# A change to a kernel

A Trainium2 kernel in raw Bass. Each change is traced through the code before it is run; then its result is given, and at the end why.

## The inputs

From the reference program:

~~~python
D_MODEL = 1024
BATCH = 1
SEQ = 1024
DEPTH = 2
N_MIXERS = 2
EPS = 1e-6
A_HEADS = 8
A_HEAD_DIM = D_MODEL // A_HEADS
A_KEY_DIM = A_HEADS * A_HEAD_DIM
A_VAL_DIM = A_HEADS * A_HEAD_DIM
A_QKV_DIM = 2 * A_KEY_DIM + A_VAL_DIM
A_IN_DIM = A_QKV_DIM + A_VAL_DIM + 2 * A_HEADS
CONV_WIDTH = 4
CHUNK = 64
B_HEADS = 8
B_HEAD_DIM = D_MODEL // B_HEADS
B_WIDTH = B_HEADS * B_HEAD_DIM
B_IN_DIM = 4 * B_WIDTH
Q_BLOCK = 128
N_A_LAYERS = (DEPTH + 1) // 2
N_B_LAYERS = DEPTH // 2
kernel_name = 'hybrid_gated_deltanet_stick_breaking'
_drawn_inputs = setup_inputs
def setup_inputs(seed: int = 0) -> dict:
    key = jax.random.key(seed)
    ks = jax.random.split(key, 14)
    f32 = jnp.float32
    x = jax.random.normal(ks[0], (BATCH, SEQ, D_MODEL), f32)
    norm_w = 1.0 + 0.02 * jax.random.normal(ks[1], (DEPTH, D_MODEL), f32)
    a_w_in = jax.random.normal(ks[2], (N_A_LAYERS, D_MODEL, A_IN_DIM), f32) * D_MODEL ** -0.5
    a_conv_w = jax.random.normal(ks[3], (N_A_LAYERS, CONV_WIDTH, A_QKV_DIM), f32) * CONV_WIDTH ** -0.5
    a_a_log = jnp.log(jax.random.uniform(ks[4], (N_A_LAYERS, A_HEADS), f32, 1.0, 16.0))
    dt = jnp.exp(jax.random.uniform(ks[5], (N_A_LAYERS, A_HEADS), f32, np.log(1e-3), np.log(1e-1)))
    a_dt_bias = dt + jnp.log(-jnp.expm1(-dt))
    a_o_norm = 1.0 + 0.02 * jax.random.normal(ks[6], (N_A_LAYERS, A_HEAD_DIM), f32)
    a_w_out = jax.random.normal(ks[7], (N_A_LAYERS, A_VAL_DIM, D_MODEL), f32) * A_VAL_DIM ** -0.5
    b_w_in = jax.random.normal(ks[8], (N_B_LAYERS, D_MODEL, B_IN_DIM), f32) * D_MODEL ** -0.5
    b_w_out = jax.random.normal(ks[9], (N_B_LAYERS, B_WIDTH, D_MODEL), f32) * B_WIDTH ** -0.5
    final_norm_w = 1.0 + 0.02 * jax.random.normal(ks[10], (D_MODEL,), f32)
    return {'x': x, 'norm_w': norm_w, 'a_w_in': a_w_in, 'a_conv_w': a_conv_w, 'a_a_log': a_a_log,
            'a_dt_bias': a_dt_bias, 'a_o_norm': a_o_norm, 'a_w_out': a_w_out,
            'b_w_in': b_w_in, 'b_w_out': b_w_out, 'final_norm_w': final_norm_w}
def setup_inputs(seed=0):
    import zlib
    import numpy as np
    out = dict(_drawn_inputs(seed))
    spreads = {}
    factors = {}
    for name, (base, spread) in spreads.items():
        noise = np.random.default_rng([zlib.crc32(name.encode()), seed]).standard_normal(out[name].shape)
        drawn = base * np.exp(spread * noise) if base else spread * noise
        out[name] = __import__('jax').numpy.asarray(drawn.astype(out[name].dtype))
    for name, factor in factors.items():
        out[name] = (out[name] * factor).astype(out[name].dtype)
    return out
~~~

## The kernel

This version passes the check below. Parts that the changes do not touch are left out, as marked.

~~~python
from contextlib import ExitStack
from math import log
import concourse.bass as bass
from concourse import mybir
ALU = mybir.AluOpType
ACT = mybir.ActivationFunctionType
F32 = mybir.dt.float32
F32R = mybir.dt.float32r
P = 128
D = 1024
T = 1024
KB = D // P
NC = T // P
# ... lines 14 to 47 left out
def build(nc, x, norm_w, a_w_in, a_conv_w, a_a_log, a_dt_bias, a_o_norm, a_w_out,
          b_w_in, b_w_out, final_norm_w, out):
    V, A, G, PE = nc.vector, nc.scalar, nc.gpsimd, nc.tensor
# ... lines 51 to 59 left out
    with ExitStack() as ctx:
# ... lines 61 to 64 left out
        psum = ctx.enter_context(nc.psum_tensor("psum", [P, 8, HALF], F32))
        u_hi = sb("u_hi", [P, KB, T], F32R)
# ... lines 67 to 69 left out
        u_lo = sb("u_lo", [P, KB, T], F32R)
# ... lines 71 to 78 left out
        w_hi = sb("w_hi", [P, 2, KB, P], F32R)
        w_lo = sb("w_lo", [P, 2, KB, P], F32R)
# ... lines 81 to 90 left out
        def xT(cb):
            return home[:, cb, :] if cb < HOME else late[:, cb - HOME, :]
# ... lines 93 to 135 left out
        after = sb("after", [P, P], F32R, delta_mem)
# ... lines 137 to 182 left out
        hi_done, lo_done = sem("hi_done"), sem("lo_done")
        proj_ready, proj_taken = sem("proj_ready"), sem("proj_taken")
# ... lines 185 to 232 left out
        inv_up = [sig(f"inv_up{g}", LEVELS - 1) for g in range(2)]
        small_const = sem("small_const")
        ks_ready = sig("ks_ready", NC - 1)
        rhs_done = sig("rhs_done", NC - 1)
        vn_ready = sig("vn_ready", NC)
        vn_done = sig("vn_done", NC)
        su_ready = sig("su_ready", NC - 1)
        state_done = sig("state_done", NC - 1)
        o_ready = sig("o_ready", 2)
        osq_done = sig("osq_done", 2)
        o_copied = sig("o_copied", 2)
        osum_ready = sig("osum_ready", 2)
        oln_done = sig("oln_done", 2)
        ors_ready = sig("ors_ready", 2)
        on_done = sig("on_done", 2)
        og_done = sig("og_done", 2)
        bqk_done = sig("bqk_done", 4)
        gn_done = sig("gn_done", 1)
        bg_done = sig("bg_done", 1)
        vt_ready = sig("vt_ready", 2)
        vt_done = sig("vt_done", 2)
        sc_ready = sig("sc_ready", NC)
        mask_done = sig("mask_done", NC)
        soft_a = sig("soft_a", NC)
        soft_b = sig("soft_b", NC)
        soft_c = sig("soft_c", NC)
        sp_done = sig("sp_done", NC)
        scan_done = sig("scan_done", NC)
        arg_done = sig("arg_done", NC)
        a_done = sig("a_done", NC)
        at_ready = sig("at_ready", 12)
        at_done = sig("at_done", 12)
        av_ready = sig("av_ready", NC)
        bo_done = sig("bo_done", 2, 1)
        block = ctx.enter_context(nc.Block())
        engines = 5
        def arrive(eng):
            eng.drain().then_inc(phase, 1)
        def all_arrived(eng, n):
            eng.wait_ge(phase, engines * n)
        B_COLS = (0, D, 3 * D, 2 * D)
        SEQ = ["gate"] + [(part, h) for h in range(2) for part in "qkv"]
# ... lines 275 to 288 stand in the diff
        def heads_of(key):
            return EARLY if key[0] == "early" else 2 if key[0] == "last" else KB
        def tiles(t, key):
            slot = NUMBER[key] % 2
            if key[0] == "last":
                return t[:, slot].rearrange("p (k c) m -> p k (c m)", k=2)
            return t[:, slot, 0:heads_of(key)]
        def load_w(eng, key, src):
            n = NUMBER[key]
            if n >= 2:
                eng.wait_ge(lo_done, n - 1)
            eng.dma_start(tiles(w_raw, key), src).then_inc(w_in[n % 2], 16)
        def split_hi(key):
            n = NUMBER[key]
            A.wait_ge(w_in[n % 2], (n // 2 + 1) * 16)
            if key in (("out", 0), ("out", 1)):
                A.wait_ge(pair_ready, FACTORS)
            elif n >= 2:
                A.wait_ge(proj_ready, FREED[SEQ[n - 2]])
            A.activation(tiles(w_hi, key), tiles(w_raw, key), ACT.Copy).then_inc(hi_done, 1)
        def split_lo(key):
            G.wait_ge(hi_done, NUMBER[key] + 1)
            G.tensor_tensor(tiles(w_lo, key), tiles(w_raw, key), tiles(w_hi, key).bitcast(F32),
                            ALU.subtract).then_inc(lo_done, 1)
        def after_next(key):
            return SEQ[NUMBER[key] + 2]
        U_ROUND = {"gate": 0, ("out", 0): 1}
        BY_K = ("gate", ("z", H - 1), ("early", 0), ("out", 0))
        def products(key, first, last):
            n, by_k, ks = NUMBER[key], key in BY_K, heads_of(key)
            for m in range(first, last):
                if by_k:
                    k, half, part = m // 6, m % 6 // 3, m % 3
                else:
                    half, k, part = m // (3 * ks), m % (3 * ks) // 3, m % 3
                if m == 0:
                    PE.wait_ge(lo_done, n + 1)
                if k == 0 and part == 0 and n > 0:
                    PE.wait_ge(proj_taken, FIRST[key] + half - 1)
                if key == ("out", 0) and k == 0 and part == 0:
                    PE.wait_ge(pair_dve, 5 * (PAIRS - 1) - half)
                if key in U_ROUND and half == 0 and part == 0:
# ... lines 331 to 333 left out
                mm = PE.matmul(psum[:, half], (w_hi, w_hi, w_lo)[part][:, n % 2, k],
                               (u_hi, u_lo, u_hi)[part][:, k, half * HALF:(half + 1) * HALF],
                               start=k == 0 and part == 0, stop=k == ks - 1 and part == 2)
                if k == ks - 1 and part == 2:
                    mm.then_inc(proj_ready, 1)
                elif key == ("z", H - 1) and half == 1 and part == 2:
                    mm.then_inc(u_free, 1)
        def last_group(i):
            half, cb, key = i // KB, i % KB, ("last", i % KB // 4)
            PE.wait_ge(lo_done, NUMBER[key] + 1)
            PE.wait_ge(proj_taken, LAST_GROUP + i - 1)
            PE.wait_ge(ol_lo, 3 + half)
            c = slice(cb % 4 * P, (cb % 4 + 1) * P)
            for k in range(2):
                for part in range(3):
                    mm = PE.matmul(psum[:, i % 2], tiles((w_hi, w_hi, w_lo)[part], key)[:, k, c],
                                   (u_hi, u_lo, u_hi)[part][:, EARLY + k, half * HALF:(half + 1) * HALF],
                                   start=k == 0 and part == 0, stop=k == 1 and part == 2)
            mm.then_inc(proj_ready, 1)
# ... lines 353 to 361 left out
        def ring(t, f):
            slot = (f // 2 + NUMBER["last", 0]) % 2
# ... lines 364 to 367 left out
        def late_square(cb):
            return sq[:, cb % 2, half_range(cb // 2 % 2)]
# ... lines 370 to 381 left out
        def factor_hi(f):
            if f < 4:
                A.wait_ge(pair_in[0], 32)
                A.wait_ge(proj_ready, LAST_GROUP + KB + (f // 2 + 1) * KB // 2)
# ... lines 386 to 391 left out
            A.activation(ring(w_hi, f), left(f), ACT.Copy).then_inc(s_hi, 1)
# ... lines 393 to 401 left out
        def factor_lo(f):
            G.wait_ge(s_hi, f + 1)
            G.tensor_tensor(ring(w_lo, f), left(f), ring(w_hi, f).bitcast(F32), ALU.subtract).then_inc(s_lo, 1)
# ... lines 405 to 415 left out
        def plain_products(first, last):
            for m in range(first, last):
                g, k, part = m // MMS, m % MMS // 3, m % 3
                name = (("p1", "p2"), ("b12", "p3"))[g // 2][k // HALF_KB]
                if k == 0 and part == 0:
                    PE.wait_ge(s_lo, 2 * (g % 2) + 2)
                    if g < 2:
                        PE.wait_ge(proj_taken, LAST_GROUP + 2 * KB - 1 + g)
                    else:
                        PE.wait_ge(pair_act, g - 1)
                if part == 0:
                    PE.wait_ge(ub_lo_dve, LO_DVE.index((name, k % HALF_KB)) + 1)
                mm = PE.matmul(psum[:, g % 2], ring((w_hi, w_hi, w_lo)[part], 2 * (g % 2) + k // HALF_KB)[:, k % HALF_KB],
                               right(*((u_hi, t_hi), (u_lo, t_lo), (u_hi, t_hi))[part], name, k % HALF_KB),
                               start=k == 0 and part == 0, stop=k == KB - 1 and part == 2)
                if k == KB - 1 and part == 2:
                    mm.then_inc(pair_ready, 1)
        def pair_products(p, first, last):
            for m in range(first, last):
                g, j, part = m // GROUP, m % GROUP // 3, m % 3
                name, f = ORDER[g], first_of(p) + g
                if j == 0 and part == 0:
                    PE.wait_ge(s_lo, f + 1)
                    if name in ("p2", "p5"):
                        PE.wait_ge(pair_act, 2 * p + (3 if name == "p2" else 4))
                    elif name in ("p7", "p4", "p3"):
                        PE.wait_ge(pair_dve, 5 * p - 5 + {"p7": 1, "p4": 2, "p3": 3}[name])
                    elif p > 1:
                        PE.wait_ge(pair_dve, 5 * p - 5 - (1 if name == "p1" else 0))
                    else:
                        PE.wait_ge(pair_act, 3 if name == "p1" else 4)
                if p == 1 and part == 0:
                    if (name, j) in LO_DVE:
                        PE.wait_ge(ub_lo_dve, LO_DVE.index((name, j)) + 1)
                    else:
                        PE.wait_ge(ub_lo_pool, LO_POOL.index((name, j)) + 1)
                mm = PE.matmul(pair_bank(p, name), ring((w_hi, w_hi, w_lo)[part], f)[:, j],
                               right(*((u_hi, t_hi), (u_lo, t_lo), (u_hi, t_hi))[part], name, j),
                               start=name in STARTS and j == 0 and part == 0, stop=j == KB // 2 - 1 and part == 2,
                               skip_group_check=name not in STARTS)
                if j == KB // 2 - 1 and part == 2:
                    mm.then_inc(pair_ready, 1)
        def tail_products(key, g, cols, ks):
            n = NUMBER[key]
            for k in ks:
                for part in range(3):
                    mm = PE.matmul(psum[:, (g - FIRST["out", 0]) % 2, 0:cols.stop - cols.start],
                                   (w_hi, w_hi, w_lo)[part][:, n % 2, k], (u_hi, u_lo, u_hi)[part][:, k, cols],
                                   start=k == 0 and part == 0, stop=k == KB - 1 and part == 2)
# ... lines 465 to 472 stand in the diff
            return [sum(fill[:s + 1]) for s in range(len(fill))]
        FILLS = {-1: ([(part, 1) for part in "qkv"], 0, [n * 3 // 4 for n in in_all(SLOT_FILL)])}
        for t in range(H - 2):
            FILLS[t] = ([("z", t)] + [(part, t + 2) for part in "qkv"], 0, in_all(SLOT_FILL))
        ENDING = [("z", H - 2), ("z", H - 1)] + [("early", cb) for cb in range(KB)]
        FILLS[H - 2] = (ENDING, 0, in_all(FILL_6))
        FILLS[H - 1] = (ENDING, sum(FILL_6), [sum(FILL_6) + n for n in in_all(FILL_7)])
        assert FILLS[H - 1][2][-1] == sum(6 * heads_of(key) for key in ENDING)
        def fill_range(t, s):
            blocks, begin, ends = FILLS[t]
            return blocks, ends[s - 1] if s else begin, ends[s]
        def fill(t, s):
            blocks, first, last = fill_range(t, s)
            for key in blocks:
                size = 6 * heads_of(key)
                lo, hi = max(first, 0), min(last, size)
                if lo < hi:
                    products(key, lo, hi)
                first, last = first - size, last - size
        def ended(t, s):
            blocks, first, last = fill_range(t, s)
            ends = []
            for key in blocks:
                size = 6 * heads_of(key)
                for half, end in enumerate((size - 3 if key in BY_K else size // 2, size)):
                    if first < end <= last:
                        ends.append((key, half))
                first, last = first - size, last - size
            return ends
        def blocks_ended(t, s):
            return [key for key, half in ended(t, s) if half == 1]
        def corners(n):
            return psum[0:SIDE, n, 0:4 * SIDE].rearrange("p (i c) -> p i c", i=4)
        def half_range(half):
            return slice(half * HALF, (half + 1) * HALF)
        STEP_AT = [sum(sum(STEP_FILL, ())[:n]) for n in range(2 * NC + 1)]
        class Fill:
            def __init__(self, run, unit):
                self.run, self.unit, self.done = run, unit, 0
            def to(self, products_before):
                while self.run is not None and self.done + self.unit <= products_before:
                    self.run(self.done // self.unit)
                    self.done += self.unit
        Q_BLOCKS = list(range(NC - 1, -1, -1))
# ... lines 517 to 530 left out
        def _(sp):
# ... lines 532 to 548 left out
            for k in range(HOME, KB):
                sp.dma_start(resid[0, k], xT(k)).then_inc(res_out, 16)
# ... lines 551 to 558 left out
            def store_o(t, half):
                og_done.wait(sp, t, half + 1)
                sp.dma_start(o_rows[t, :, half_range(half)], o_nrm[:, :]).then_inc(o_out[half], 16)
            def load_next(key):
                load_w(sp, key, wao_v[:, 0:EARLY, key[1] * P:(key[1] + 1) * P] if key[0] == "early" else of_a(key))
            for t in range(-1, H - 2):
                n = NUMBER["v", t + 2]
# ... lines 566 to 585 left out
            for k in range(HOME, KB):
                sp.dma_start(xT(k), resid[0, k]).then_inc(late_in, 16)
            for cb in range(HOME + 1, KB):
                load_next(("early", cb))
            for i in range(2):
                load_w(sp, ("last", i), wao_v[:, EARLY:H, i * HALF:(i + 1) * HALF])
            def load_pair(p):
                if p == 0:
                    sp.wait_ge(lo_done, NUMBER["last", 1] + 1)
# ... lines 595 to 601 left out
            def store_b(h, part_no):
                half = 1 - part_no
                bo_done.wait(sp, h, part_no + 1)
                sp.dma_start(b_rows[h][:, half_range(half)], o_row[:, h % 2, half_range(half)]).then_inc(o_out[h % 2], 16)
            load_pair(0)
            load_pair(1)
            for k in range(KB):
                sp.wait_ge(proj_taken, LAST_GROUP + KB + k + 1)
                sp.dma_start(resid[1, k], xT(k)).then_inc(res_out, 16)
# ... lines 611 to 624 left out
            for key in TAIL[2:4]:
# ... lines 626 to 628 left out
            for k in (0, 1):
                sp.dma_start(xT(k), resid[1, k]).then_inc(x_in[k], 16)
            all_arrived(sp, 2)
            for k in range(2, KB):
                sp.dma_start(xT(k), resid[1, k]).then_inc(x_in[k], 16)
            for key in TAIL[4:]:
                load_w(sp, key, wbo_v[:, :, key[1] * P:(key[1] + 1) * P])
                if key == TAIL[5]:
# ... lines 637 to 644 left out
        def _(pool):
# ... lines 646 to 669 left out
            def levels(first, last, n):
                for l in range(first, last):
# ... lines 672 to 717 left out
            def early_lo(k):
                pool.wait_ge(oe_hi, k + 1)
                G.tensor_tensor(u_lo[:, k, :], o_raw[:, k, :], u_hi[:, k, :].bitcast(F32),
# ... lines 721 to 750 left out
            def add_b_squares():
                for cb in range(1, KB):
# ... lines 753 to 755 left out
                    r = half_range(0)
                    G.tensor_tensor(acc[:, r], acc[:, r], sq[:, cb % 2, r], ALU.add).then_inc(b_acc, 1)
            def input_lo(name, first=0, last=HALF_KB):
                for j in range(first, last):
                    pool.wait_ge(ub_hi, HI_ORDER.index((name, j)) + 1)
                    src = b12[:, j] if name == "p4" else right(o_raw, t_raw, name, j)
                    G.tensor_tensor(right(u_lo, t_lo, name, j), src, right(u_hi, t_hi, name, j).bitcast(F32),
# ... lines 763 to 800 left out
            for key in TAIL[2:]:
                split_lo(key)
        @block.scalar
        def _(act):
            def square(rnd, cb):
                if cb >= 3:
                    acc_done.wait(act, rnd, cb - 2)
                A.activation(acc[:, :] if cb == 0 else sq[:, cb % 2], xT(cb), ACT.Square
                             ).then_inc(sq_done.handle, 1)
            def input_hi(name, j):
                dst, src, scale = right(u_hi, t_hi, name, j), right(o_raw, t_raw, name, j), 1.0
                if name in ("p1", "p2", "p3"):
                    cb = j if name == "p1" else HALF_KB + j
                    if cb >= EARLY:
                        act.wait_ge(proj_ready, LAST_GROUP + KB * (1 if name == "p2" else 2))
                    src = xT(cb)[:, half_range(1 if name == "p3" else 0)]
# ... lines 817 to 826 left out
            def scaled_b12(j):
                A.activation(b12[:, j], xT(j)[:, half_range(1)], ACT.Copy,
                             scale=cols[:, NORM_COL + KB + j:NORM_COL + KB + j + 1]).then_inc(b12_done, 1)
            def b_square(cb):
                r = half_range(0)
                if cb >= 3:
                    act.wait_ge(b_acc, cb - 2)
                A.activation(acc[:, r] if cb == 0 else sq[:, cb % 2, r], xT(cb)[:, r], ACT.Square).then_inc(b_sq, 1)
            def b_square_late(cb):
# ... lines 836 to 839 left out
                A.activation(late_square(cb), xT(cb)[:, half_range(1)], ACT.Square).then_inc(b_sq, 1)
            def u_upper(rnd, cb):
                col = NORM_COL + KB * rnd + cb
                A.activation(u_hi[:, cb, :], xT(cb), ACT.Copy, scale=cols[:, col:col + 1]
# ... lines 844 to 849 left out
            def output_upper(k):
                if k < H - 1:
                    act.wait_ge(o_back[k], 32 if k < EARLY else 16)
                A.activation(u_hi[:, k, :], o_raw[:, k, :], ACT.Copy).then_inc(u_hi_done, 1)
            def take(key, half, dst):
                act.wait_ge(proj_ready, FIRST[key] + half + 1)
                A.activation(dst, psum[:, half], ACT.Copy).then_inc(proj_taken, 1)
            A.preload_act_table_set(LN_EXP)
            def transposed(cb):
                if cb % 2 == 0:
                    for half in range(2):
                        act.wait_ge(xt_ready, 2 * cb + half + 1)
                        A.activation(xT(cb)[:, half_range(half)], psum[:, (2 * cb + half) % 6 + 2],
# ... lines 863 to 877 left out
            for half in range(2):
                take("gate", half, gate_T[:, half_range(half)])
# ... lines 880 to 916 left out
            def silu_vz(t):
# ... lines 918 to 920 left out
                if t >= 0:
                    act.wait_ge(proj_taken, FIRST["z", t] + 2)
# ... lines 923 to 939 left out
            def late_hi(t, half):
                og_done.wait(act, t, half + 1)
                A.activation(u_hi[:, t, half_range(half)], o_raw[:, t, half_range(half)], ACT.Copy
                             ).then_inc(ol_hi, 1)
            def early_hi(k):
                act.wait_ge(o_back[k], 16)
                A.activation(u_hi[:, k, :], o_raw[:, k, :], ACT.Copy).then_inc(oe_hi, 1)
# ... lines 947 to 957 left out
            def prepare(h, s):
# ... lines 959 to 969 left out
                if s == 2:
                    for n, (dst, bk) in enumerate(((flat(decT[:, c]), 6), (eg, 4))):
                        args_ready.wait(act, h, n + 1)
                        A.activation(dst, banks(bk), ACT.Exp).then_inc(dec_ready.handle, 1)
# ... lines 974 to 1021 left out
            for i in range(2 * KB):
# ... lines 1023 to 1026 left out
                act.wait_ge(proj_taken, LAST_GROUP + i + 1)
# ... lines 1028 to 1042 left out
            def take_plain(g):
                act.wait_ge(pair_ready, g + 1)
                A.activation(b_raw[:, g % 2, half_range(g // 2)], psum[:, g % 2], ACT.Copy).then_inc(pair_act, 1)
            def take_pair(p, name):
                first = 0 if p % 2 == 0 else 2
                n, dst = (1, b_raw[:, first + 1]) if name == "p1" else (2, b_raw[:, first])
# ... lines 1049 to 1056 left out
                A.activation(dst[:, half_range(0)], pair_bank(p, name), ACT.Copy).then_inc(pair_act, 1)
# ... lines 1058 to 1091 left out
            def softplus(h, s, last_weights=False):
                w, slot, bk = (Q_BLOCKS[s] + 1) * P, s % 2, 2 + 2 * (s % 2)
                mask_done.wait(act, h, s + 1)
                A.activation(soft[:, slot, 0:w], banks(bk)[:, 0:w], ACT.Abs).then_inc(soft_a.handle, 1)
# ... lines 1096 to 1107 left out
                        ended_pair(14 * h + 10)
                    fill.to(STEP_AT[2 * s])
                    if not follow and s == 0:
                        split_hi(("out", 0))
                    if s + 2 < NC:
                        softplus(h, s + 2)
                    elif follow:
                        softplus(h + 1, s + 2 - NC, s == NC - 2)
                    if not follow and s == 0:
                        split_hi(("out", 1))
                    fill.to(STEP_AT[2 * s + 1])
                    if s == 1:
                        gn_done.wait(act, h, 1)
                        bo_done.wait(act, h - 1, 2)
                        A.activation(b_g[:, :], b_raw[:, 2], ACT.Silu).then_inc(bg_done.handle, 1)
                        A.preload_act_table_set(LN_EXP)
                    if not follow and s < H - 1:
                        output_upper(s)
                fill.to(2 * PAIR - GROUP)
            softplus(0, 0)
            for f in range(6, 10):
                ended_pair(f)
            softplus(0, 1)
            for h in range(H - 1):
                attend(h, True)
            attend(H - 1, False)
            arrive(act)
            all_arrived(act, 2)
            output_upper(H - 1)
            def inverse_rms_of_tokens(n):
                act.wait_ge(fin_ready, n + 1)
                if n > 0:
                    act.wait_ge(fin_sum, n)
                A.activation(sq[:, 0], banks(FIN_BANKS[n]), ACT.Square,
                             accum_out=fin_s[:, n, 0:1]).then_inc(fin_sum, 1)
                act.wait_ge(fin_sum, n + 1)
                A.activation(fin_s[:, n, 1:2], fin_s[:, n, 0:1], ACT.Ln, bias=eps_d[:, 0:1], scale=1.0 / D
                             ).then_inc(fin_ln, 1)
                act.wait_ge(fin_ln, n + 1)
                A.activation(fin_s[:, n, 1:2], fin_s[:, n, 1:2], ACT.Exp, scale=-0.5).then_inc(fin_rs, 1)
            for j in range(2, len(TAIL)):
                split_hi(TAIL[j])
                if TAIL[j - 2] in FIN_BEHIND:
                    inverse_rms_of_tokens(FIN_BEHIND[TAIL[j - 2]])
            for n in range(4, NC):
                inverse_rms_of_tokens(n)
        @block.vector
        def _(dve):
            def u_lower(rnd, cb):
                col = NORM_COL + KB * rnd + cb
                dve.wait_ge(u_hi_done, KB * rnd + cb + 1)
                V.scalar_tensor_tensor(out=u_lo[:, cb, :], in0=xT(cb), scalar=cols[:, col:col + 1],
                                       in1=u_hi[:, cb, :].bitcast(F32), op0=ALU.mult, op1=ALU.subtract
                                       ).then_inc(u_lo_done, 1)
            def input_lo(name, j):
                dst, hi = right(u_lo, t_lo, name, j), right(u_hi, t_hi, name, j).bitcast(F32)
                dve.wait_ge(ub_hi, HI_ORDER.index((name, j)) + 1)
                if name in ("p6", "b12"):
                    V.tensor_tensor(dst, b12[:, j] if name == "b12" else right(o_raw, t_raw, name, j), hi, ALU.subtract).then_inc(ub_lo_dve, 1)
                else:
                    cb = j if name == "p1" else HALF_KB + j
                    col = NORM_COL + KB + cb
                    V.scalar_tensor_tensor(out=dst, in0=xT(cb)[:, half_range(1 if name == "p3" else 0)],
                                           scalar=cols[:, col:col + 1], in1=hi, op0=ALU.mult, op1=ALU.subtract
                                           ).then_inc(ub_lo_dve, 1)
            def difference_t1(j):
                dve.wait_ge(b12_done, j + 1)
                dve.wait_ge(col_done, 1)
                V.scalar_tensor_tensor(out=right(o_raw, t_raw, "p5", j), in0=xT(j)[:, half_range(0)],
                                       scalar=minus_col[:, j:j + 1], in1=b12[:, j], op0=ALU.mult, op1=ALU.add
                                       ).then_inc(t_made, 1)
            def sums_t(j):
                low_col, high_col = NORM_COL + KB + j, NORM_COL + KB + HALF_KB + j
                t3, t2, t4 = right(o_raw, t_raw, "p7", j), right(o_raw, t_raw, "p6", j), b12[:, j]
                n = HALF_KB + 3 * j
                dve.wait_ge(b12_done, j + 1)
                dve.wait_ge(proj_taken, LAST_GROUP + KB + HALF_KB + j + 1)
                V.scalar_tensor_tensor(out=t3, in0=xT(HALF_KB + j)[:, half_range(1)],
                                       scalar=cols[:, high_col:high_col + 1], in1=b12[:, j],
                                       op0=ALU.mult, op1=ALU.subtract).then_inc(t_made, 1)
                dve.wait_ge(t_made, n + 1)
                V.scalar_tensor_tensor(out=t2, in0=xT(j)[:, half_range(0)], scalar=cols[:, low_col:low_col + 1],
                                       in1=t3, op0=ALU.mult, op1=ALU.add).then_inc(t_made, 1)
                dve.wait_ge(t_made, n + 2)
                V.scalar_tensor_tensor(out=t4, in0=xT(HALF_KB + j)[:, half_range(0)],
                                       scalar=cols[:, high_col:high_col + 1], in1=t2,
                                       op0=ALU.mult, op1=ALU.subtract).then_inc(t_made, 1)
            def take_pair(p, name):
                first = 0 if p % 2 == 0 else 2
                one, two = b_raw[:, first], b_raw[:, first + 1]
                before, after_half = half_range(0), half_range(1)
# ... lines 1199 to 1216 left out
            def output_lower(k):
                dve.wait_ge(u_hi_done, KB + k + 1)
                V.tensor_tensor(u_lo[:, k, :], o_raw[:, k, :], u_hi[:, k, :].bitcast(F32),
# ... lines 1220 to 1229 left out
            def transposed(cb):
                if cb % 2 == 1:
                    for half in range(2):
                        dve.wait_ge(xt_ready, 2 * cb + half + 1)
                        V.tensor_copy(xT(cb)[:, half_range(half)],
# ... lines 1235 to 1276 left out
            def conv_tap(h, tap_no):
# ... lines 1278 to 1280 left out
                if w == 0:
# ... lines 1282 to 1287 left out
                    dve.wait_ge(proj_taken, FIRST["qkv"[s], h] + 2)
# ... lines 1289 to 1293 left out
            def take_a(key, half):
# ... lines 1295 to 1309 left out
                dve.wait_ge(proj_ready, FIRST[key] + half + 1)
                V.tensor_tensor(raw[:, slot, 3 + half * HALF:3 + (half + 1) * HALF], psum[:, half],
                                rsb[:, half_range(half)], ALU.mult).then_inc(proj_taken, 1)
            def add_output(cb, group, first_late):
                half = (group - FIRST["early", 0]) % 2 if group < LAST_GROUP else (group - LAST_GROUP) // KB
                if cb >= HOME:
                    dve.wait_ge(late_in, first_late)
                dve.wait_ge(proj_ready, group + 1)
                V.tensor_tensor(xT(cb)[:, half_range(half)], psum[:, group % 2], xT(cb)[:, half_range(half)], ALU.add
                                ).then_inc(proj_taken, 1)
            def take(key, half):
                if key[0] == "early":
                    add_output(key[1], FIRST[key] + half, 16 * (KB - HOME))
                else:
                    take_a(key, half)
            def late_lo(t, half, n):
                dve.wait_ge(ol_hi, n)
                V.tensor_tensor(u_lo[:, t, half_range(half)], o_raw[:, t, half_range(half)],
                                u_hi[:, t, half_range(half)].bitcast(F32), ALU.subtract
# ... lines 1329 to 1337 left out
            def norm_o(t, half):
# ... lines 1339 to 1344 left out
                if t >= EARLY:
                    dve.wait_ge(proj_ready, FIRST["z", H - 1] + 2)
                    dst = o_raw[:, t, half_range(half)]
                V.tensor_tensor(dst, o_nrm[:, :], z_s[:, half_range(half)], ALU.mult).then_inc(og_done.handle, 1)
# ... lines 1349 to 1524 left out
            def softplus_sum(h, s):
                w, slot, bk = (Q_BLOCKS[s] + 1) * P, s % 2, 2 + 2 * (s % 2)
                soft_c.wait(dve, h, s + 1)
                V.scalar_tensor_tensor(out=soft[:, slot, 0:w], in0=banks(bk)[:, 0:w], scalar=0.0,
# ... lines 1529 to 1536 left out
            def exponent(h, s):
                w, slot, bk = (Q_BLOCKS[s] + 1) * P, s % 2, 2 + 2 * (s % 2)
                scan_done.wait(dve, h, s + 1)
                V.tensor_tensor(stick[:, slot, 0:w], banks(bk)[:, 0:w], stick[:, slot, 0:w],
# ... lines 1541 to 1586 left out
                        mask(h, s + 2)
                        if s == 5:
                            scale_qk(h + 1, slice(0, P))
                    else:
                        mask(h + 1, s + 2 - NC)
                    if s == NC - 1:
                        fill.to(STEP_AT[2 * s + 1] - GROUP)
                        copy_aT(h, s, 0)
                    scan(*ahead)
                    if s == 0:
                        scale_v(h, 0)
                    if s < NC - 1:
                        copy_aT(h, s, 0)
                    exponent(*ahead)
                    fill.to(STEP_AT[2 * s + 1])
                    copy_aT(h, s, 1)
                    if s == 0:
                        scale_v(h, 1)
                    if s == 4:
                        gate_out(h, 0)
                gate_out(h, 1)
                fill.to(2 * PAIR - GROUP)
            dve.sem_inc(bo_done.handle, 2)
            dve.wait_ge(res_out, 16 * (KB - HOME + KB))
            dve.wait_ge(nrs_done, 2)
            for part in (slice(0, 2 * P), slice(2 * P, T)):
                scale_qk(0, part)
            ended_pair(5)
            dve.wait_ge(consts, CONSTS_A + 2)
            mask(0, 0)
            ended_pair(7)
            rms_by_tokens(1)
            softplus_sum(0, 0)
            ended_pair(8)
            scan(0, 0)
            ended_pair(9)
            exponent(0, 0)
            mask(0, 1)
            dve.wait_ge(rst_done, 2)
            for h in range(H - 1):
                attend(h, True)
            attend(H - 1, False)
# ... lines 1629 to 1639 stand in the diff
                    dve.wait_ge(fin_in, 16)
                dve.wait_ge(fin_rs, n + 1)
                if n >= 4:
                    dve.wait_ge(out_done[n % 4], 16 * (n // 4))
# ... lines 1644 to 1652 stand in the diff
            for i in range(2):
                g = FIRST[TAIL[-1]] + i
                dve.wait_ge(proj_ready, g + 1)
                V.tensor_tensor(xT(KB - 1)[:, QUARTERS[i]], psum[:, (g - FIRST["out", 0]) % 2, 0:2 * P],
                                xT(KB - 1)[:, QUARTERS[i]], ALU.add).then_inc(proj_taken, 1)
            for n in range(4, NC):
                normalise(n)
        @block.tensor
        def _(pe):
            def block_sum(rnd):
                acc_done.wait(pe, rnd, KB - 1)
                pe.wait_ge(consts_d, 2)
                for half in range(2):
                    mm = PE.matmul(psum[:, 2 + half], ones[:, :], acc[:, half * HALF:(half + 1) * HALF],
                                   start=True, stop=True)
                mm.then_inc(nsum_ready, 1)
            def rms_to_tokens(rnd):
                pe.wait_ge(nrs_done, rnd + 1)
                for n in range(NC):
                    mm = PE.matmul(psum[:, 5, n:n + 1], rsb[:, n * P:(n + 1) * P], ident[:, 0:1],
                                   start=True, stop=True)
                mm.then_inc(rst_ready, 1)
            pe.wait_ge(consts, 2)
            pe.wait_ge(par_in, 48)
            PE.transpose(psum[:, 0, 0:P], rows[:, :], ident[:, :]).then_inc(cols_ready, 1)
            pe.wait_ge(cols_done, 1)
            for cb in range(KB):
                pe.wait_ge(x_in[cb], 16)
                for half in range(2):
                    n = 2 * cb + half
                    if n >= 6:
                        m = n - 6
                        pe.wait_ge((xt_act, xt_dve)[m // 2 % 2], 2 * (m // 4) + m % 2 + 1)
                    for i in range(4):
                        mm = PE.transpose(psum[:, n % 6 + 2, i * P:(i + 1) * P],
                                          x_stage[:, 4 * half + i, cb * P:(cb + 1) * P], ident[:, :])
                    mm.then_inc(xt_ready, 1)
                if cb >= 3:
                    products("gate", 6 * (cb - 3), 6 * (cb - 2))
            products("gate", 6 * (KB - 3), 6 * KB)
            pe.wait_ge(xt_act, KB)
            pe.wait_ge(xt_dve, KB)
            block_sum(0)
            arrive(pe)
            products(("q", 0), 0, MMS)
            rms_to_tokens(0)
            pe.wait_ge(proj_taken, 2)
            for n in range(NC):
                mm = PE.transpose(gate_bank[:, n, :], gate_T[:, n * P:(n + 1) * P], ident[:, :])
            mm.then_inc(gate_pe, 1)
# ... lines 1703 to 1757 left out
            def prepare(h, s):
                c = h % 2
                if s == 0:
# ... lines 1761 to 1764 left out
                    for n in range(2):
                        sq_ready.wait(pe, h, n + 1)
                        for half in range(2):
                            mm = PE.matmul(psum[:, 4 + 2 * n + half], ones[:, :], sq_kq[n][:, half_range(half)],
                                           start=True, stop=True)
                        mm.then_inc(sums_ready.handle, 1)
                if s == 2:
                    sum_in.wait(pe, h, 2)
                    ln_done.wait(pe, h, 2)
                    for mask, bk in ((after[:, :], 6), (ones_r[:, :], 4)):
                        for half in range(2):
                            for i in range(2):
                                mm = PE.matmul(bank(bk + half), mask, half_of(sumT[:, i], half),
# ... lines 1778 to 1784 left out
                if s == 4:
                    norm_done.wait(pe, h, 2)
                    for half in range(2):
                        if half == 1:
                            dec_ready.wait(pe, h, 3)
                        for src, bk in ((kT, (6, 4)[half]), (qT, (7, 5)[half])):
                            for i in range(4):
                                n = 4 * half + i
                                mm = PE.matmul(psum[:, bk, i * P:(i + 1) * P], kT[:, c, n, :], src[:, c, n, :],
# ... lines 1794 to 1859 left out
            def late_squares(first, last):
                for cb in range(first, last):
                    pe.wait_ge(b_sq, KB + cb + 1)
                    PE.matmul(psum[:, 3], ones[:, :], late_square(cb), start=cb == 0, stop=cb == KB - 1).then_inc(b_sum, 1)
                if last == KB:
                    PE.matmul(psum[:, 2], ones[:, :], acc[:, half_range(0)], start=True, stop=True).then_inc(nsum_ready, 1)
# ... lines 1866 to 1871 left out
            def project(h, first, last):
                for p in range(2):
                    lo, hi = max(first - PAIR * p, 0), min(last - PAIR * p, PAIR)
                    if lo < hi:
                        pair_products(2 * h + p, lo, hi)
            def scores(h, s):
                w, bk, qb = (Q_BLOCKS[s] + 1) * P, 2 + 2 * (s % 2), Q_BLOCKS[s]
                for c in range(0, w, HALF):
                    n = min(HALF, w - c)
                    mm = PE.matmul(psum[:, bk + c // HALF, 0:n], b_q[:, qb * P:(qb + 1) * P],
# ... lines 1882 to 1895 left out
            def weigh(h, s):
                qb = Q_BLOCKS[s]
                t = slice(qb % 4 * P, (qb % 4 + 1) * P)
                at_done.wait(pe, h, sum(gs <= s for gs, _ in GROUPS))
                if s == 0:
                    vt_done.wait(pe, h, 2)
                elif s == 4:
                    bo_done.wait(pe, h, 1)
                for blk in range(qb + 1):
                    mm = PE.matmul(psum[:, 7, t], b_v[:, blk, :], aT[:, s % 2, blk],
                                   start=blk == 0, stop=blk == qb)
                mm.then_inc(av_ready.handle, 1)
            def transpose_v(h, half):
                if half == 0:
                    pe.wait_ge(pair_act, 4 * h + 5)
                    pe.wait_ge(pair_dve, 10 * h + 4)
                    bo_done.wait(pe, h - 1, 2)
                else:
                    vt_done.wait(pe, h, 1)
                for i in range(4):
                    n = 4 * half + i
                    mm = PE.transpose(psum[:, 7, i * P:(i + 1) * P],
                                      b_raw[:, 3, n * P:(n + 1) * P], ident[:, :])
                mm.then_inc(vt_ready.handle, 1)
            def attend(h, follow):
                fill = Fill(None if not follow else lambda m: project(h + 1, m, m + 1), 1)
                for s in range(NC):
                    middle, step_end = STEP_AT[2 * s + 1:2 * s + 3]
                    if s + 2 < NC:
                        arg_done.wait(pe, h, s + 1)
                        scores(h, s + 2)
                    elif follow:
                        if s + 2 == NC:
                            bqk_done.wait(pe, h + 1, 4)
                        arg_done.wait(pe, h, s + 1)
                        scores(h + 1, s + 2 - NC)
                    if s == 0:
                        fill.to(FIRST_FILL)
                        transpose_v(h, 0)
                    transpose_a(h, s, 0)
                    if s >= 1:
# ... lines 1937 to 1942 stand in the diff
                    transpose_a(h, s, 1)
                    if s == NC - 1:
                        weigh(h, s)
                    fill.to(step_end)
            bqk_done.wait(pe, 0, 4)
            scores(0, 0)
            pair_products(1, 2 * GROUP, 4 * GROUP)
            rms_to_tokens(1)
            pair_products(1, 4 * GROUP, 6 * GROUP)
            pe.wait_ge(rst_done, 2)
            scores(0, 1)
            pair_products(1, 6 * GROUP, PAIR)
# ... lines 1955 to 1966 stand in the diff
                    pe.wait_ge(fin_done, {3: 1, 4: 2, 5: 3, 7: 4}[n])
                for cb in range(KB):
                    mm = PE.transpose(psum[:, FIN_BANKS[n] + cb // 4, cb % 4 * P:(cb % 4 + 1) * P],
# ... lines 1970 to 1976 stand in the diff
            key, g = TAIL[-1], FIRST[TAIL[-1]]
            pe.wait_ge(lo_done, NUMBER[key] + 1)
            pe.wait_ge(proj_taken, g - 1)
            tail_products(key, g, QUARTERS[0], range(KB)).then_inc(proj_ready, 1)
            pe.wait_ge(proj_taken, g)
            tail_products(key, g + 1, QUARTERS[1], range(KB // 2))
            transpose_tokens(4)
            tail_products(key, g + 1, QUARTERS[1], range(KB // 2, KB)).then_inc(proj_ready, 1)
            for n in range(5, NC):
                transpose_tokens(n)
_INS = ["x", "norm_w", "a_w_in", "a_conv_w", "a_a_log", "a_dt_bias", "a_o_norm", "a_w_out",
        "b_w_in", "b_w_out", "final_norm_w"]
def kernel(**inputs):
    import numpy as np
    import concourse.bacc as bacc
    from concourse.bass_utils import run_bass_kernel_spmd
    nc = bacc.Bacc("TRN2", target_bir_lowering=False, num_devices=1, dynamic_dma_scratch_size=1024)
    arrays, args = {}, []
    for name in _INS:
        a = np.ascontiguousarray(inputs[name])
        arrays[f"in_{name}"] = a
        args.append(nc.dram_tensor(f"in_{name}", a.shape, mybir.dt.from_np(a.dtype), kind="ExternalInput").ap())
    out = nc.dram_tensor("out", inputs["x"].shape, F32, kind="ExternalOutput").ap()
    build(nc, *args, out)
    r = run_bass_kernel_spmd(nc, [arrays], core_ids=[0])
    return r.results[0]["out"]
~~~

## The check

Each version is built for the chip and then run in the instruction-level simulator with its race detector on. The run must end, and the outputs must be finite and agree with the reference within bounds. A version can fail by a data race, a semaphore race, a deadlock, NaN or inf, wrong values, a read of memory that it has not written, or a refusal by the build. The simulator fills memory that was never written with NaN and refuses most reads of bytes that still belong to an earlier tile.

## Change 1, to the kernel above

~~~diff
--- before.py
+++ after.py
@@ -275,14 +275,14 @@
         for t in range(H):
             SEQ += [("z", t)] + ([(part, t + 2) for part in "qkv"] if t + 2 < H else [])
         SEQ += [("early", cb) for cb in range(KB)] + [("last", i) for i in range(2)]
-        TAIL = [("out", cb) for cb in range(KB)] + [("again", cb) for cb in range(1, KB)]
+        TAIL = [("out", cb) for cb in range(KB)] + [("again", cb) for cb in range(2, KB)]
         SEQ += TAIL
         NUMBER = {key: n for n, key in enumerate(SEQ)}
         FIRST, FREED = {}, {}
         n_groups = 0
         for key in SEQ:
             FIRST[key] = n_groups
-            n_groups += 8 if key[0] == "last" else 1 if key in TAIL[1:-1] else 2
+            n_groups += 8 if key[0] == "last" else 1 if key in TAIL[2:-1] else 2
             FREED[key] = n_groups
         FREED["last", 0] -= 4
         LAST_GROUP = FIRST["last", 0]
@@ -465,8 +465,20 @@
             return mm
         def tail_group(key):
             PE.wait_ge(lo_done, NUMBER[key] + 1)
-            PE.wait_ge(proj_taken, FIRST[key] - 1)
+            PE.wait_ge(proj_taken, FIRST["out", 0] + key[1] - 1 if key in TAIL[2:4] else FIRST[key] - 1)
             tail_products(key, FIRST[key], half_range(int(key[0] == "again")), range(KB)).then_inc(proj_ready, 1)
+        SECOND_BANKS = (3, 5)
+        SECOND_AT = ((0, 2), (2, 4), (4, 5), (5, 6), (6, 7))
+        def second_block(half, first, last):
+            if first == 0:
+                PE.wait_ge(lo_done, NUMBER["out", 1] + 1)
+            for k in range(first, last):
+                for part in range(3):
+                    mm = PE.matmul(psum[:, SECOND_BANKS[half]], (w_hi, w_hi, w_lo)[part][:, NUMBER["out", 1] % 2, k],
+                                   (u_hi, u_lo, u_hi)[part][:, k, half_range(half)],
+                                   start=k == 0 and part == 0, stop=k == KB - 1 and part == 2)
+            if last == KB:
+                mm.then_inc(proj_ready, 1)
         QUARTERS = [slice(HALF + i * 2 * P, HALF + (i + 1) * 2 * P) for i in range(2)]
         FIN_BEHIND = {TAIL[9 + n]: n for n in range(4)}
         def in_all(fill):
@@ -1629,11 +1641,12 @@
             arrive(dve)
             all_arrived(dve, 2)
             def add_block(key, half):
-                cb, g = key[1], FIRST[key] + (half if key == ("out", 0) else 0)
+                cb, g = key[1], FIRST[key] + (half if key in TAIL[:2] else 0)
                 if half == 0:
                     dve.wait_ge(x_in[cb], 32)
                 dve.wait_ge(proj_ready, g + 1)
-                V.tensor_tensor(xT(cb)[:, half_range(half)], psum[:, (g - FIRST["out", 0]) % 2],
+                bk = SECOND_BANKS[half] if key == TAIL[1] else (g - FIRST["out", 0]) % 2
+                V.tensor_tensor(xT(cb)[:, half_range(half)], psum[:, bk],
                                 xT(cb)[:, half_range(half)], ALU.add).then_inc(proj_taken, 1)
             def normalise(n):
                 if n == 0:
@@ -1644,9 +1657,10 @@
                 V.scalar_tensor_tensor(out=fin_o[:, n % 4], in0=banks(FIN_BANKS[n]), scalar=fin_s[:, n, 1:2],
                                        in1=fin_w[:, :], op0=ALU.mult, op1=ALU.mult).then_inc(fin_done, 1)
             output_lower(H - 1)
-            for half in range(2):
-                add_block(("out", 0), half)
-            for j in range(1, len(TAIL) - 1):
+            for key in TAIL[:2]:
+                for half in range(2):
+                    add_block(key, half)
+            for j in range(2, len(TAIL) - 1):
                 add_block(TAIL[j], int(TAIL[j][0] == "again"))
                 if TAIL[j - 1] in FIN_BEHIND:
                     normalise(FIN_BEHIND[TAIL[j - 1]])
@@ -1937,6 +1951,8 @@
                         weigh(h, s - 1)
                     if not follow and s >= 1:
                         products(("out", 0), 6 * s - 6, 6 * s)
+                        if s >= 3:
+                            second_block(0, *SECOND_AT[s - 3])
                     fill.to(middle)
                     if s == 0:
                         transpose_v(h, 1)
@@ -1955,12 +1971,15 @@
             for h in range(H - 1):
                 attend(h, True)
             attend(H - 1, False)
+            second_block(1, 0, KB - 1)
             bo_done.wait(pe, H - 1, 2)
             arrive(pe)
             products(("out", 0), 6 * KB - 6, 6 * KB)
+            for half in range(2):
+                second_block(half, KB - 1, KB)
             def transpose_tokens(n):
                 if n == 0:
-                    pe.wait_ge(proj_taken, FIRST["again", 1])
+                    pe.wait_ge(proj_taken, FIRST["again", 2])
                 elif n in (4, 6):
                     pe.wait_ge(proj_taken, n_groups - (n == 4))
                 if n in (3, 4, 5, 7):
@@ -1970,7 +1989,7 @@
                                       xT(cb)[:, n * P:(n + 1) * P], ident[:, :])
                 mm.then_inc(fin_ready, 1)
             all_arrived(pe, 2)
-            for key in TAIL[1:-1]:
+            for key in TAIL[2:-1]:
                 tail_group(key)
                 if key in FIN_BEHIND:
                     transpose_tokens(FIN_BEHIND[key])
~~~

### Trace

1. The hunks in order.
   - `TAIL` loses `("again", 1)`, and groups of size 1 become `TAIL[2:-1]`. This touches `SEQ`, `NUMBER`, `FIRST`, `FREED` and `n_groups`.
   - `tail_group` gets another `proj_taken` threshold for `TAIL[2:4]`. A new `second_block` writes PSUM banks 3 and 5 from the `("out", 1)` weight slot.
   - `add_block` takes two halves for `TAIL[:2]` and reads banks 3 and 5 for `TAIL[1]`.
   - The DVE tail loop starts at `j = 2`.
   - PE `attend` calls `second_block(0, ...)` at s = 3 to 7.
   - After `attend`, PE runs `second_block(1, 0, 7)`, and k = 7 of both halves after `products`. The `transpose_tokens(0)` threshold becomes `FIRST["again", 2]`.
   - The PE tail loop runs over `TAIL[2:-1]`.

2. Numbering. `TAIL` had 8 + 7 = 15 entries and now has 8 + 6 = 14: out 0..7 at indices 0..7, again 2..7 at 8..13. With G = `FIRST["out", 0]`, out 0 holds G and G+1, out 1 holds G+2 and G+3, out 2 is G+4, out 7 is G+9, again 2 is G+10, again 6 is G+14, again 7 holds G+15 and G+16, and `n_groups` = G+17.

3. Are the `proj_ready` increments in that order? `products(("out", 0), 42, 48)` ends both halves of out 0, giving G+1 and G+2. The two `second_block(half, 7, 8)` calls give G+3 and G+4. Then each `tail_group` adds one. All are on PE, where the Trainium skill's TensorE page says matmuls start and complete in program order. `split_hi` for out 2 waits for `FREED["out", 0]` = G+2 and for out 3 G+4, so both weight slots are overwritten only after their last reader.

4. Banks 0 and 1 in the tail. Out 2 goes to bank (4 % 2) = 0 and waits `proj_taken` >= G+1, the take of out 0 half 0. Out 3 goes to bank 1 and waits G+2. Out 4 goes to bank 0 and waits G+5, the take of out 2. Again 2 (G+10) is in bank 0 and waits G+9, the take of out 6 (G+8) from that bank. The DVE uses the same parity, so no group is overwritten unread.

5. Can `second_block` hit bank 3 while scores live there? `scores` writes banks 2+2*(s%2) onward, with w = (8-s)*128. Bank 3 is last used at s = 2 (w = 768). From s = 4 on, w <= 512 uses bank 2 or 4 only. At iteration s = 3 PE has passed `arg_done.wait(pe, h, s + 1)` = 4, so `exponent` for steps 0..3, the last reader of `banks(bk)`, has finished. Bank 5 is last used at s = 3 (w = 640). Its block is issued after the whole `attend`, which waited `arg_done` 6 at s = 5. Both banks are free.

6. Inputs of `second_block`. At s = 3, `products` has just covered k = 2 and the block reads k = 0, 1. At s = 4 it has covered k = 3 and the block reads 2, 3. At s = 5, 6, 7 it has covered k = 4, 5, 6 and the block reads 4, 5, 6. k = 7 follows `products(..., 42, 48)`. The waits on `u_lo` belong to `U_ROUND` at part 0, in lines left out, but they stand in front of the same k. The weights have `lo_done` >= `NUMBER["out", 1] + 1` in both first calls. Where Pool issues that split is in lines left out, so whether this earlier wait forms a cycle is not settled by the print.

7. Accumulation. `start` is only at k = 0, part 0, and `stop` at k = 7, part 2. Nothing else printed starts a group in bank 3 or 5 between the parts. The operands are as in `tail_products`, with 512 fp32 columns in one bank. The sums survive.

8. `add_block` for out 1: half 0 has g = G+2 and bank 3, half 1 has g = G+3 and bank 5, matching `SECOND_BANKS`. `x_in[1]` is waited at half 0. `transpose_tokens(0)` waits G+10, meaning both halves of out 1 and every first half up to out 7 have been taken, so a reuse of banks 3 and 5 by `FIN_BANKS` comes after those reads.

9. Does the unaltered line `FIN_BEHIND = {TAIL[9 + n]: n for n in range(4)}` still fit its three users? It now maps indices 9, 10, 11, 12 (again 3, 4, 5, 6) to n = 0, 1, 2, 3.
   - PE: `for key in TAIL[2:-1]` covers indices 2..12, so it transposes n = 0, 1, 2, 3.
   - ACT: `for j in range(2, len(TAIL))` ends at j = 13 and tests `TAIL[j - 2]`, at most index 11. So `inverse_rms_of_tokens` runs for n = 0, 1, 2.
   - DVE: `for j in range(2, len(TAIL) - 1)` ends at j = 12 and tests `TAIL[j - 1]`, at most index 11. So `normalise` runs for n = 0, 1, 2.
   Under the old length of 15, ACT reached j - 2 = 12 and DVE reached j - 1 = 12, so both covered n = 3.

10. Does a later loop pick n = 3 up? ACT goes on with `for n in range(4, NC)`, and DVE, after the two quarters of again 7, with `for n in range(4, NC)`. Both are printed whole, and n = 3 appears in neither.

11. Following ACT into n = 4. `fin_ready` >= 5 is reachable: PE's `transpose_tokens(3)` waits `fin_done` 1 and `transpose_tokens(4)` waits `fin_done` 2 and `proj_taken` G+16, and all of these arrive. Next comes `act.wait_ge(fin_sum, n)` = 4. `fin_sum` has been raised once each by n = 0, 1, 2, so it stands at 3. The only increment is on the `Square` in this same function, behind this wait. ACT stops for good.

12. The others. `fin_rs` stays at 3, so DVE's `normalise(4)`, which waits `fin_rs` >= 5, never passes. `fin_done` stays at 3: `transpose_tokens(5)` needs 3 and passes, n = 6 passes after `proj_taken` = G+17, and `transpose_tokens(7)` needs 4 and stands. ACT, DVE and PE wait, and no outstanding instruction can release them.

13. Weighing. The bank, weight-slot and `proj_taken` changes close on printed lines. The missing n = 3 is a count that no schedule can alter, and ACT waits for `fin_sum` 4 with 3 reachable. No printed access races before that point. The forecast is a hang in the final normalisation, with the unseen place of Pool's out 1 split only able to add an earlier hang of the same kind.

Verdict before the run: it deadlocks (chance of passing: 3 in 100).

### Result

The version deadlocked.

~~~text
DeadlockException: Deadlock detected!
simulate(): machine quiescent with 25 timeline(s) still parked — deadlock:
  core 0 I-14272: parked on SemWait { wait: SyncWait { sync_type: semaphore, id: 165, ant_name: Some("fin_done"), wait_mode: sem_ge_imm, wait_value: Some(4), wait_reg: None }, receive_overhead_ns: 29 }
  core 0 I-14294: parked on SemWait { wait: SyncWait { sync_type: semaphore, id: 96, ant_name: Some("barrier_Pool_Activation_PE_DVE_SP_gather"), wait_mode: sem_ge_imm, wait_value: Some(4), wait_reg: None }, receive_overhead_ns: 8 }
  core 0 I-3295: parked on SemWait { wait: SyncWait { sync_type: semaphore, id: 162, ant_name: Some("fin_sum"), wait_mode: sem_ge_imm, wait_value: Some(4), wait_reg: None }, receive_overhead_ns: 8 }
[cut]
~~~

## Trying a fix

Steps 9 to 12 found it. `fin_sum` with `wait_value: Some(4)` is ACT at n = 4 in step 11, and `fin_done` with `Some(4)` is PE's `transpose_tokens(7)` in step 12. The printed message is cut. `FIN_BEHIND` must start at index 8, where `("again", 2)` now stands.

~~~diff
--- before.py
+++ after.py
@@ -481,5 +481,5 @@
                 mm.then_inc(proj_ready, 1)
         QUARTERS = [slice(HALF + i * 2 * P, HALF + (i + 1) * 2 * P) for i in range(2)]
-        FIN_BEHIND = {TAIL[9 + n]: n for n in range(4)}
+        FIN_BEHIND = {TAIL[8 + n]: n for n in range(4)}
         def in_all(fill):
             return [sum(fill[:s + 1]) for s in range(len(fill))]
~~~

Indices 8 to 11 restore the keys `("again", 2)` to `("again", 5)`. ACT's `TAIL[j - 2]` and DVE's `TAIL[j - 1]` both reach 11, so n = 3 is handled before n = 4. `transpose_tokens(0)` waits for G+10, which the take of out 7 supplies before again 2 is needed. The remaining risk is a race or wrong value behind the hang, at `FIN_BANKS` or in left-out lines; the early bank 3 and 5 work ran without a reported fault. Chance of passing: 92 in 100.

The patched version passed the check.

The patched version ran to the end within bounds (not run on a chip), which confirms the shifted index. The patch cures the fault, adds no wait and keeps all of the change. The cause's "`FIN_BEHIND` must start at index 8" is too strong: the closing loops of ACT and DVE could take n = 3 instead. The passing check shows no race at `FIN_BANKS`, without deriving its left-out values.

## Why change 1 failed

Each token block has to be handled by PE, ACT and DVE alike, because each engine waits for counts that another one raises, and ACT also waits for its own `fin_sum`, which counts every block before the current one. ACT and DVE lag behind PE in `TAIL`, so the last key of `FIN_BEHIND` has to leave room for that lag, unless the closing loops of ACT and DVE take its block instead. Before the change it was `("again", 5)`, two entries before the end of `TAIL`, and this protected the loops. With the change it was `("again", 6)`, one entry before the end, so PE transposed n = 3 but ACT and DVE never handled it. The waits are the kernel's own semaphore counts, so a chip would hang as well.

The trace in hindsight. Step 9 decided it, by setting the unaltered `FIN_BEHIND` against the three loop bounds; steps 10 to 12 carried it to the stuck waits, and they hold. Steps 6 and 13 left open whether Pool's split of `("out", 1)`, in left-out lines, could add an earlier cycle; the patched version keeps that early wait and runs to the end, so it does not. Step 6 also took the `u_lo` waits of `U_ROUND` from left-out lines, and the patched version keeps those reads unchanged.

To carry over. When a list that drives several engines' loops loses or gains an entry, recompute for each engine which keys of any table indexed into that list its loop still reaches, including each engine's lag such as `TAIL[j - 2]`, and compare with where its closing loop starts.
